# A change to a kernel

A Trainium2 kernel in Tile. Each change is traced through the code before it is run; then its result is given, and at the end why.

## The inputs

From the reference program:

~~~python
D_MODEL = 1024
BATCH = 1
SEQ = 1024
DEPTH = 2
N_MIXERS = 2
CONV_WIDTH = 3
HEAD_DIM = 64
N_Q_HEADS = D_MODEL // HEAD_DIM
N_KV_HEADS = 4
GROUP = N_Q_HEADS // N_KV_HEADS
WINDOW = 128
BLOCK = 128
D_FF = ((8 * D_MODEL // 3 + 255) // 256) * 256
QKV_WIDTH = (N_Q_HEADS + 2 * N_KV_HEADS) * HEAD_DIM
N_CONV_LAYERS = (DEPTH + 1) // 2
N_ATTN_LAYERS = DEPTH // 2
EPS = 1e-6
kernel_name = "hybrid_shortconv_swa_sink_alibi_swiglu"
_drawn_inputs = setup_inputs
def setup_inputs(seed: int = 0) -> dict:
    key = jax.random.key(seed)
    ks = jax.random.split(key, 14)
    f32 = jnp.float32
    d = D_MODEL
    def w(k, shape, fan_in):
        return jax.random.normal(k, shape, f32) * (fan_in ** -0.5)
    return {
        "x": jax.random.normal(ks[0], (BATCH, SEQ, d), f32),
        "conv_w_in": w(ks[1], (N_CONV_LAYERS, d, 3 * d), d),
        "conv_w": w(ks[2], (N_CONV_LAYERS, CONV_WIDTH, d), CONV_WIDTH),
        "conv_w_out": w(ks[3], (N_CONV_LAYERS, d, d), d),
        "attn_w_qkv": w(ks[4], (N_ATTN_LAYERS, d, QKV_WIDTH), d),
        "attn_q_gain": 1.0 + 0.05 * jax.random.normal(ks[5], (N_ATTN_LAYERS, HEAD_DIM), f32),
        "attn_k_gain": 1.0 + 0.05 * jax.random.normal(ks[6], (N_ATTN_LAYERS, HEAD_DIM), f32),
        "attn_sinks": 0.5 * jax.random.normal(ks[7], (N_ATTN_LAYERS, N_Q_HEADS), f32),
        "attn_w_o": w(ks[8], (N_ATTN_LAYERS, N_Q_HEADS * HEAD_DIM, d), N_Q_HEADS * HEAD_DIM),
        "norm_mixer": 1.0 + 0.05 * jax.random.normal(ks[9], (DEPTH, d), f32),
        "norm_ffn": 1.0 + 0.05 * jax.random.normal(ks[10], (DEPTH, d), f32),
        "ffn_w_gate_up": w(ks[11], (DEPTH, d, 2 * D_FF), d),
        "ffn_w_down": w(ks[12], (DEPTH, D_FF, d), D_FF),
    }
def setup_inputs(seed=0):
    import zlib
    import numpy as np
    out = dict(_drawn_inputs(seed))
    spreads = {}
    factors = {'attn_q_gain': 6.288, 'attn_k_gain': 6.275, 'attn_sinks': 200.0}
    for name, (base, spread) in spreads.items():
        noise = np.random.default_rng([zlib.crc32(name.encode()), seed]).standard_normal(out[name].shape)
        drawn = base * np.exp(spread * noise) if base else spread * noise
        out[name] = __import__('jax').numpy.asarray(drawn.astype(out[name].dtype))
    for name, factor in factors.items():
        out[name] = (out[name] * factor).astype(out[name].dtype)
    return out
~~~

## The kernel

This version passes the check below. Parts that the changes do not touch are left out, as marked.

~~~python
import heapq
from collections import deque
from contextlib import ExitStack
from types import SimpleNamespace
import concourse.bass as bass
import concourse.tile as tile
from concourse import mybir
from concourse._compat import with_exitstack
F32 = mybir.dt.float32
F32R = mybir.dt.float32r
AF = mybir.ActivationFunctionType
ALU = mybir.AluOpType
P = 128
D = 1024
T = 1024
NK = D // P
NB = T // P
HD = 64
NH = 16
DFF = 2816
NF = DFF // P
# ... lines 22 to 24 left out
NKV = 4
# ... lines 26 to 28 left out
C_GAIN = 0
# ... lines 30 to 39 left out
SUB = P // 2
# ... lines 41 to 45 left out
KEYS_AS_PAIR = 4
# ... lines 47 to 51 left out
KINDS = 7
SUMS = {2: 3, 3: 0, 5: 2, 6: 1}
GROUP = 4
HALF = T // 2
# ... lines 56 to 61 left out
def trunk_kernel(ctx: ExitStack, tc: tile.TileContext, xT, small, w_in, w_out, w_q, w_v, w_o, w_gu, w_dn, out):
    nc = tc.nc
    sb = ctx.enter_context(tc.tile_pool(name="sb", bufs=1))
    pm = ctx.enter_context(tc.tile_pool(name="pm", bufs=1, space=bass.MemoryType.PSUM))
    dve, act, pool, pe = nc.vector, nc.scalar, nc.gpsimd, nc.tensor
    uid = [0]
    def slot(tag, shape=(P, D), dtype=F32, bufs=1):
        uid[0] += 1
        return sb.tile(list(shape), dtype, tag=tag, name=f"{tag}_{uid[0]}", bufs=bufs)
# ... lines 71 to 74 left out
        return pm.tile([P, 512], F32, tag=tag, name=f"{tag}_{uid[0]}", bufs=4 if tag == "acc" else 1)
    def plain(ap):
        return ap.bitcast(F32)
# ... lines 78 to 107 left out
    def load_w(src, n, hi_eng=act, lo_eng=dve):
# ... lines 109 to 130 left out
    def product(ps, w, operands, n=None):
# ... lines 132 to 138 left out
        for src, c in ps.parts:
# ... lines 140 to 145 left out
        slot(tag, bufs=2)
# ... lines 147 to 156 left out
    def finish_x(stage, m, first, hi_eng=act, ss_eng=pool, parts=1):
# ... lines 158 to 180 left out
        act.activation(y, t, AF.Exp, scale=-0.5)
# ... lines 182 to 195 left out
        ps = bank("P3")
# ... lines 197 to 200 left out
    def token_r_rows():
# ... lines 202 to 204 left out
        hi, lo = slot("G3", dtype=F32R), slot("G4", dtype=F32R)
        m, t, rb = slot("G2"), slot("G5"), slot("G0")
# ... lines 207 to 221 left out
        for src, c in ps.parts:
# ... lines 223 to 225 left out
        ps = Acc()
# ... lines 227 to 231 left out
    def conv_layer(follow):
# ... lines 233 to 247 left out
        ps = bank("P3")
# ... lines 249 to 277 left out
        line = Line()
        at = line.at
        line.end = -2 * 18 * MM
# ... lines 281 to 283 left out
        rows = [None, None]
        r = {}
        def mean():
# ... lines 287 to 323 left out
        plan_ = [("bx", 1), ("bx", 2), ("bx", 3), ("cc", 2), ("bx", 4), ("bx", 5), ("cc", 4), ("bx", 6), ("bx", 7), ("cc", 6)]
# ... lines 325 to 336 left out
        def keep(name, ps, tag, t):
            it = {}
            def copy(i):
                if not it:
                    it["x"] = slot(tag)
                act.copy(it["x"][:, halves[i]], ps.half(i))
# ... lines 343 to 345 left out
        def scale(h, m):
# ... lines 347 to 352 left out
        def part(p, odd, h):
# ... lines 354 to 393 left out
        def taps(j, h, u_of, t):
            w = [cst[:, C_CONV + i * NK + j : C_CONV + i * NK + j + 1] for i in range(NCONV)]
            c = halves[h]
            def first():
# ... lines 398 to 413 left out
        def unit_product(u, k, tag, direct):
# ... lines 415 to 424 left out
            else:
                raw_of = {
# ... lines 427 to 502 left out
        def unit_weights(u, t):
# ... lines 504 to 511 left out
            def first():
# ... lines 513 to 574 left out
        C_OF = {0: (0, 0), 1: (0, 0), 2: (0, 1), 3: (1, 1), 4: (1, 0), 5: (1, 1), 6: (0, 1)}
# ... lines 576 to 580 left out
        def out_product(u, k):
# ... lines 582 to 587 left out
            odd, h = C_OF[k]
            return get, 2 * u + odd, h
        def lead_in(done):
# ... lines 591 to 638 left out
            first = {}
# ... lines 640 to 690 left out
    class Line:
# ... lines 692 to 696 left out
        def at(self, t, f, *args):
            self.n += 1
            heapq.heappush(self.heap, (t, self.n, f, args))
        def work(self, n, f, *args):
            self.parts.append((self.end, f, args))
            self.end += n * MM
# ... lines 703 to 725 left out
    def added_sums(dst, parts, line, t, gap):
        def copy(i):
            if isinstance(parts[i], list):
                for j, part in enumerate(parts[i]):
                    nc.sync.dma_start(dst[i][j], part)
            else:
                nc.sync.dma_start(dst[i], parts[i])
# ... lines 733 to 736 left out
        for i, (to, of) in enumerate(((0, 2), (2, 3), (3, 0), (1, 3))):
# ... lines 738 to 748 left out
    def sums_in_place(it, i=0, n=2):
        raw = it["raw"]
# ... lines 751 to 760 left out
    def split_steps(out_hi, out_lo, raw, lo_eng=dve):
# ... lines 762 to 765 left out
    def split_steps_of_minus(out_hi, out_lo, raw, lo_eng=dve):
# ... lines 767 to 770 left out
    def scheme(line, ring_tags, before=None):
        at = line.at
        units = {}
        def rooms(tags):
# ... lines 775 to 790 left out
        raws = before.raws if before else {"n": 0}
# ... lines 792 to 796 left out
        def split_granule(it, raw_of, n, room, t, lo_eng=dve):
            def hi():
                w, it["tag"] = room()
                it["w"] = w
                raw = raw_of()
                it["steps"] = split_steps(w[:, 0, 0 : n * P], w[:, 1, 0 : n * P], raw, lo_eng)
                it["steps"][0]()
            at(t, hi)
            at(t + 0.8, lambda: it["steps"][1]())
# ... lines 806 to 817 left out
        def ring_granule(n, ops_of, j, bank_of, start, stop, src=None, raw_of=None, room=None, split=True, lo_eng=dve, lead=LEAD):
            it = {}
            t = line.end
            if src is not None:
                at(t - lead - 7.0, load_raw, it, src, n)
                raw_of = lambda: it["raw"]
# ... lines 824 to 835 left out
        return SimpleNamespace(
            units=units,
            rooms=rooms,
            ring=ring,
            raws=raws,
            ring_room=ring_room,
            load_raw=load_raw,
            split_granule=split_granule,
# ... lines 844 to 849 left out
        def put(k, p, src, t, lo_eng=dve, minus=False):
# ... lines 851 to 861 left out
    def channel_mixer(layer, next_stage, src_of, operands, raw_tags, extra_tags, keep_tags, slots, begin_with=(), first_w=None, line=None, lead_in=None, before=None, follow=None):
        line = line or Line()
        at = line.at
# ... lines 865 to 870 left out
        units, rooms, ring, ring_room = tools.units, tools.rooms, tools.ring, tools.ring_room
        load_raw, split_granule, granule_work = tools.load_raw, tools.split_granule, tools.granule_work
# ... lines 873 to 883 left out
                    it["steps"] = split_steps(it["w"].hi[:, c], it["w"].lo[:, c], it["w"].raw[:, c])
# ... lines 885 to 903 left out
        def tail_part(h, m, ks):
# ... lines 905 to 908 left out
            for k in ks:
                def three(k=k):
                    hi, lo = w()
# ... lines 912 to 926 left out
        def tail_done(h, m, t):
            c = slice(h * HALF, h * HALF + HALF)
            aside = layer == 0 and h == 1 and m % 2
            first = (h, aside) not in begun
# ... lines 931 to 951 left out
        def half_chain(h, t):
            v = {}
            def mean():
# ... lines 955 to 958 left out
            def guess():
# ... lines 960 to 972 left out
        def scale(h, m):
            c = slice(h * HALF, h * HALF + HALF)
            g0 = C_GAIN + (1 if layer == 0 else 3) * NK
            g = cst[:, g0 + m : g0 + m + 1]
            dve.scalar_tensor_tensor(X[m][:, c], X[m][:, c], g, units["rows", h], ALU.mult, ALU.mult)
# ... lines 978 to 1019 left out
        for odd in (0, 1):
# ... lines 1021 to 1083 left out
        def unit_product(u, k, tag, direct):
# ... lines 1085 to 1099 left out
            else:
                raw_of = {
# ... lines 1102 to 1190 left out
        def unit_weights(u, t):
# ... lines 1192 to 1198 left out
            def first():
# ... lines 1200 to 1215 left out
        def next_operand(m, h, t):
# ... lines 1217 to 1222 left out
            def lo():
# ... lines 1224 to 1226 left out
            at(t + 0.9, lo)
        def down_product(u, k, granules):
# ... lines 1229 to 1240 left out
            t = line.end
            m, h = {0: (m1, 0), 1: (m1, 0), 2: (m1, 1), 3: (m2, 1), 4: (m2, 0), 5: (m2, 1), 6: (m1, 1)}[k]
            c = slice(h * HALF, h * HALF + HALF)
            op = ALU.subtract if k in (3, 4, 6) else ALU.add
# ... lines 1245 to 1250 left out
            first = (k, u) in ((1, 0), (5, 0))
            def square():
                sq = slot(f"s{h}", (P, HALF)) if first else slot("WL", (P, HALF), bufs=2)
                act.activation(sq, X[m][:, c], AF.Square)
                if first:
# ... lines 1256 to 1259 left out
            if not first:
# ... lines 1261 to 1264 left out
        steady_begins = line.end
        steady(GROUP, 0)
        steady(GROUP, 1)
        begin = line.end + 7 * (NF - GROUP) * unit - 2 * unit
        for u in range(GROUP, NF):
            more = u + 1 < NF
            unit_weights(u, line.end)
# ... lines 1272 to 1288 left out
        if layer == 0:
            first_added_sums(1, line, begin + 10.0, 18.0)
            for i, (u, n) in enumerate(((0, 2), (2, 2), (KEYS_AS_PAIR, 1))):
# ... lines 1292 to 1297 left out
        staging = deque(["G10", "G11"])
        at(begin - 5 * unit, staging.append, "G8")
        at(begin + 8.5, staging.append, "G9")
        def load_hidden(k, i, t, t_split):
            n = min(2, PAIRS - 2 * i)
            it = {}
            def load():
                it["tag"] = staging.popleft()
                it["raw"] = slot(it["tag"], (P, 2, HALF))[:, 0:n]
                nc.sync.dma_start(it["raw"], hidden[layer][i][k, 0:n].rearrange("j p c -> p j c"))
            def hi():
                o = HB[k][i] = slot(slots2[k][i], (P, 2, 2, HALF), F32R)
                split = split_steps_of_minus if k in (4, 6) else split_steps
                it["steps"] = split(o[:, 0:n, 0, :], o[:, 0:n, 1, :], it["raw"])
                it["steps"][0]()
            def lo():
                it["steps"][1]()
                staging.append(it["tag"])
            at(t, load)
            at(t_split, hi)
            at(t_split + 1.2, lo)
        for i, d in enumerate((7.6, 7.0, 4.7, 4.2, 3.2, 1.6)):
            load_hidden(0, i, begin - d * unit, begin - (d - 2.2) * unit)
        for k in range(1, KINDS):
            s = begin + GROUP * down * k
# ... lines 1323 to 1327 left out
        for m, d in ((0, 1.0), (2, 1.5), (1, 2.0), (3, 2.5), (4, 17.0), (6, 20.0), (5, 22.0), (7, 22.5)):
            at(begin + d, load_x, m)
# ... lines 1330 to 1332 left out
        assert abs(line.end - begin - GROUP * down) < 1e-3
        for k in range(1, KINDS):
            if k == KINDS - 1 and next_stage is not None:
                t = line.end
                for i, (m, h) in enumerate([(m, 0) for m in range(NK)] + [(m, 1) for m in range(1, NK, 2)]):
# ... lines 1338 to 1346 left out
    def after_silu(op):
        issue_behind(op, state["silu"], "of use to the attention layer only")
    def attention_layer():
        line = yield
        at = line.at
        begin = line.end
# ... lines 1353 to 1356 left out
        def constants():
            dve.tensor_scalar(sinks, sinks, -1.0, None, ALU.mult)
            dve.scalar_tensor_tensor(qkg, qkg, 1.0 / HD**0.5, cst[:, C_KG : C_KG + 1], ALU.mult, ALU.mult)
# ... lines 1360 to 1364 left out
        def head_mean(st):
            m = slot("hr_m", (P, NB, 2), bufs=2)
            dve.scalar_tensor_tensor(
                m,
                st[:, 0 : 2 * NB].rearrange("p (b h) -> p b h", h=2),
                1.0 / HD,
# ... lines 1371 to 1379 left out
        def head_guess(y, inv):
            act.activation(y, y, AF.Exp, scale=-0.5)
# ... lines 1382 to 1389 left out
        it = {}
# ... lines 1391 to 1393 left out
        def operand_sums(p, tags, t):
            s = {}
            even, odd = 2 * p, 2 * p + 1
            ge, go = (cst[:, C_GAIN + 2 * NK + m : C_GAIN + 2 * NK + m + 1] for m in (even, odd))
            mo = minus_gain[:, odd : odd + 1]
            def first():
                if len(tags) == 2:
                    s["tiles"] = [slot(tag, (P, 2, 2, HALF), F32R) for tag in tags]
                    s["t"] = [a[:, i] for a in s["tiles"] for i in (0, 1)]
                else:
                    s["t"] = [slot(tag, (P, 2, HALF), F32R) for tag in tags]
                summed[p] = s["t"]
                if not workspace:
                    rooms_ = [slot(tag) for tag in ("G7", "G4")]
# ... lines 1408 to 1410 left out
                act.activation(s["b12"], X[even][:, hi_half], AF.Copy, scale=ge)
            def sum_(i):
                raw = s["raw"]
                of, g, less = (
                    (X[even][:, lo_half], ge, s["b12"]),
                    (X[odd][:, hi_half], mo, raw[0]),
                    (X[odd][:, hi_half], go, s["b12"]),
                    (X[odd][:, lo_half], mo, raw[1]),
                )[i]
                dve.scalar_tensor_tensor(raw[i], of, g, less, ALU.mult, ALU.subtract)
            def hi(i):
                act.copy(s["t"][i][:, 0], s["raw"][i])
            def lo(i):
                dve.tensor_tensor(s["t"][i][:, 1], s["raw"][i], plain(s["t"][i][:, 0]), ALU.subtract)
            def store_one(i):
                nc.gpsimd.dma_start(q_ops[p, i], plain(s["t"][i]).rearrange("p j c -> p (j c)"))
            def store(i):
                dst = q_ops[p, 2 * i : 2 * i + 2].rearrange("k p c -> p k c")
                nc.gpsimd.dma_start(dst, plain(s["tiles"][i]).rearrange("p k j c -> p k (j c)"))
            at(t, first)
            for n, i in enumerate((0, 2, 1, 3)):
                at(t + 0.7 + 0.7 * n, sum_, i)
                at(t + 1.45 + 0.7 * n, hi, i)
                at(t + 3.5 + 0.7 * n, lo, i)
            for i in (0, 1) if len(tags) == 2 else range(4):
                at(t + 6.4, store if len(tags) == 2 else store_one, i)
        def project_v(q):
            ps = []
            for i in range(4):
                if i % 2 == 0:
                    pb = bank("acc")
                ps.append(pb[:, (i % 2) * 256 : (i % 2) * 256 + 256])
                t = slice((4 * q + i) * P, (4 * q + i + 1) * P)
                for k in range(NK):
                    wh, wl = it["wv"][k // 4]
                    c = slice((k % 4) * 256, (k % 4) * 256 + 256)
                    pe.matmul(ps[i], xs[k][:, 0, t], wh[:, c], start=k == 0, stop=False)
# ... lines 1448 to 1462 stand in the diff
            copy = act.copy if eng is act else eng.tensor_copy
            copy(wide.rearrange("p (b h d) -> p b h d", b=4, h=2), y.unsqueeze(3).to_broadcast([P, 4, 2, HD]))
        def turn_blocks(pb, wide):
            for b in range(4):
                t = slice(b * P, (b + 1) * P)
# ... lines 1468 to 1473 left out
        def score_buffers():
            g2 = slot("G2")
            s_bufs.append(slot("s0", (P, 2, 2 * P)))
# ... lines 1477 to 1480 left out
        def keys_and_values():
# ... lines 1482 to 1486 left out
            def split_v(q):
                raw = it["wv", q].raw
                hi, lo = (slot(f"G{8 + 2 * i + q}", dtype=F32R) for i in (0, 1))
                dve.tensor_copy(hi, raw)
                dve.tensor_tensor(lo, raw, plain(hi), ALU.subtract)
                it.setdefault("wv", []).append((hi, lo))
            t = begin
# ... lines 1494 to 1501 left out
            def mean():
# ... lines 1503 to 1510 left out
                dve.tensor_scalar(m, it["ps"][:, 0:NB], 1.0 / D, EPS, ALU.mult, ALU.add)
                dve.tensor_scalar(it["eps"], m, EPS, None, ALU.mult)
                rsqrt(it["r"], m, (P, NB))
            def part(g, e, i):
                if g not in kz:
                    kz[g] = pair_slot(f"A{g}"), pair_slot(f"A{g + 2}")
                hi, lo = kz[g]
                raw = key_raw[g]
                rows, rest = (slice(x * HD, (x + 1) * HD) for x in (e, 1 - e))
                if i == 0:
# ... lines 1521 to 1529 stand in the diff
                    it["v", q] = project_v(q)
                line.work(51, f)
            project_values(0)
            line.work(4, mean)
            at(line.end + 0.05, token_rows)
            project_values(1)
            operand_sums(3, ("G8", "G10", "G9", "G11"), line.end + 0.1)
# ... lines 1537 to 1546 left out
        seq = [(KEYS_AS_PAIR, k) for k in KEY_ORDER] + [(u, k) for u in range(NK // 2) for k in QUERY_ORDER]
        n_first = 2 * KINDS
        rooms = {}
        even_raw = {}
        last_raw = {}
        def pair_rooms():
            wr = slot("WR", (P, 2, 4 * P), bufs=2)
            rooms["held"] = slot("WR", (P, 2, HALF), bufs=2)
            rooms["spare"] = slot("WH", (P, 2, HALF), F32R, bufs=2)
            rooms["odd"] = slot("WH", bufs=2)
            wl = [slot("WL", (P, 2, 4 * P), F32R, bufs=2) for _ in range(2)]
            g0, g1 = (slot(f"G{i}", (P, 2, 4 * P)) for i in (0, 1))
            rooms["raws"] = [x[:, i] for x in (wr, g0, g1) for i in (0, 1)]
            rooms["grans"] = wl + [rooms["spare"], slot("G2", (P, 2, 4 * P), F32R)]
            rooms["banks"] = [bank(f"P{i}") for i in range(3)]
# ... lines 1562 to 1568 stand in the diff
                src = {0: w_q[0, u][:, 0], 1: w_q[0, u][:, 1], 4: w_q[1, u][:, 1]}
                src = src[k] if k in src else q_sums[SUMS[k], u][:, 0 : 4 * P]
                nc.sync.dma_start(raw_room(j), src)
            elif j == len(seq):
                nc.sync.dma_start(raw_room(j).rearrange("p (k c) -> p k c", c=P), w_o[0][:, 0 : len(early), :])
        def split_granule(j, hi_eng=dve, lo_eng=pool):
            g, raw = gran_room(j), raw_room(j)
            act.copy(g[:, 0], raw) if hi_eng is act else hi_eng.tensor_copy(g[:, 0], raw)
            lo_eng.tensor_tensor(g[:, 1], raw, plain(g[:, 0]), ALU.subtract)
        def bank_of(u, k):
            four = rooms["banks"]
            return four[2] if k in (4, 5, 6) else four[(u + 1) % 2 if k != 1 else u % 2]
        def raw_of_even(u):
            name = "key" if u == KEYS_AS_PAIR else "query"
            if name not in even_raw:
                even_raw[name] = slot("G3" if u == KEYS_AS_PAIR else "G7")
                if u == KEYS_AS_PAIR:
                    key_raw[0] = even_raw[name]
            return even_raw[name]
        def raw_of_odd(u):
            if u == KEYS_AS_PAIR:
                if 1 not in key_raw:
                    key_raw[1] = slot("G4")
                return key_raw[1], None
            if u + 1 < NK // 2:
                return rooms["odd"], None
# ... lines 1595 to 1598 left out
        def finish(u, k, soon):
            held = lambda i: rooms["held"][:, i]
            even = lambda h: raw_of_even(u)[:, halves_of[h]]
            odd = lambda h: raw_of_odd(u)[0][:, halves_of[h]]
            ps = lambda: bank_of(u, k)
            if k == 0:
                soon(lambda: act.copy(held(1), ps()))
            if k == 5:
                soon(lambda: act.activation(held(0), ps(), AF.Copy, scale=-1.0))
            if k == 2:
                soon(lambda: act.copy(even(1), ps()))
            if k == 6:
                soon(lambda: dve.tensor_tensor(even(1), ps(), even(1), ALU.add))
# ... lines 1612 to 1619 stand in the diff
            return xs[2 * p + (k != 0)][:, :, halves_of[k == 6]]
        def three(j, p, x):
            u, k = seq[j]
            ps, g = bank_of(u, k), gran_room(j)
            c = slice(p * P, (p + 1) * P)
            begin, end = k in (0, 1, 4, 5) and p == 0, p == NK // 2 - 1
            for i, (w, b) in enumerate(((0, 0), (0, 1), (1, 0))):
                pe.matmul(ps, g[:, w, c], x[:, b, :], start=begin and i == 0, stop=end and i == 2, skip_group_check=True)
                yield
        def first_pairs():
            begins = {}
            at(begin + 1.0, pair_rooms)
            s = {}
            def squares(g, h):
                if h == 0:
                    s["side", g] = slot(f"G{5 + g}")
                c = halves_of[h]
                act.activation(s["side", g][:, c], key_raw[g][:, c], AF.Square)
            def stats(g):
                s["st", g] = bank("P3")
                head_stats(s["st", g], s["side", g], 0, NB)
# ... lines 1641 to 1643 left out
            def guess(g):
                s["t", g] = head_guess(s["y", g], None)
            def newton(g):
                head_newton(s["y", g], s["t", g], s["m", g])
            def wide(g, q):
                spread(act, s["side", g][:, halves_of[q]], s["y", g][:, 4 * q : 4 * q + 4, :])
            def rows(g, q):
                s["rows"] = bank("P3")
                turn_blocks(s["rows"], s["side", g][:, halves_of[q]])
            def scale(g, q):
                raw = key_raw[g][:, halves_of[q]]
                dve.scalar_tensor_tensor(raw, raw, qkg, s["rows"], ALU.mult, ALU.mult)
            def all_of(steps):
                for _ in steps:
# ... lines 1658 to 1662 left out
            def stats_work(g):
                line.work(4, stats, g)
                t = line.end
                at(t + 0.1, log, g)
                at(t + 0.9, guess, g)
                at(t + 1.6, newton, g)
                for q in (0, 1):
                    at(t + 2.4 + 0.6 * q, wide, g, q)
# ... lines 1671 to 1724 stand in the diff
                act.activation(t["side"][h], t["raw"][:, h * 512 : h * 512 + 512], AF.Square)
            def stats_of():
                t["st"] = bank(pos["free"])
                for h in (0, 1):
                    head_stats(t["st"], t["side"][h], 4 * h, 4)
            def mean():
                t["m"] = head_mean(t["st"])
                t["y"] = head_log(t["m"])
            def guess():
                t["t"] = head_guess(t["y"], cst[:, C_INVS + 2 * i : C_INVS + 2 * i + 2])
            def newton():
                head_newton(t["y"], t["t"], t["m"])
            def halves(e):
                rows = [slice(0, HD), slice(HD, P)]
                return rows[e], rows[1 - e]
            def raw_half(h, rows):
                return t["raw"][rows, h * 512 : h * 512 + 512].rearrange("p (s q) -> p s q", q=SUB)
            def part_hi(h, e):
                rows, _ = halves(e)
                if h == 0 and e == 0:
# ... lines 1745 to 1756 stand in the diff
                (first + 0.5, [lambda: squares(1)]),
                (1.5 + first, [stats_of, mean]),
                (2 + first, [guess, newton]),
                (rows[0] - 1.5, [lambda: wide_of(0)]),
                (rows[0] - 0.5, [lambda: wide_of(1)]),
                (rows[0], [lambda: rows_of(0)]),
                (rows[1], [lambda: rows_of(1)]),
                (rows[1], [lambda: part_hi(0, 0), lambda: part_hi(0, 1)]),
                (rows[1] + 0.5, [lambda: part_lo(0, 0)]),
                (rows[1] + 1, [lambda: part_lo(0, 1)]),
                (rows[1] + 1.5, [lambda: part_hi(1, 0), lambda: part_hi(1, 1), lambda: part_lo(1, 0)]),
# ... lines 1768 to 1774 stand in the diff
            s = 2 * b + sub
            k0 = max(s - 2, 0) * SUB
            return k0, (s + 1) * SUB - k0
        def scores(i, b):
            hi, lo = kz[i // 4]
            g = i % 2
            ps = bank("P0").rearrange("p (e c) -> p e c", e=2)
            for sub in (0, 1):
# ... lines 1783 to 1786 left out
                pe.matmul(ps[:, sub, 0:n], q, lo[:, g, kc], start=False, stop=True)
            S[i, b] = {"ps": ps}
        def maxima(i, b):
# ... lines 1790 to 1794 left out
            for sub in (0, 1):
                _, n = sub_keys(b, sub)
                end = (3 + sub) * SUB
                live = s[:, sub, end - n : end]
# ... lines 1799 to 1809 left out
                u["live"].append(live)
                u["mx"].append(mx)
        def exponents(i, b):
# ... lines 1813 to 1815 left out
            for sub in (0, 1):
                live = u["live"][sub]
                den = sums[i // 2, b // 4][:, (2 * b + sub) % 8, i % 2 : i % 2 + 1]
                act.activation(live, live, AF.Exp, bias=u["mx"][sub], scale=-1.0, accum_out=den)
# ... lines 1820 to 1827 left out
        def turn_hi(i, b):
            ps = PT[i, b]
            both = slot(f"G{b % 2}", (P, 2, 2, 2, P), F32R)
            f = key_blocks(b)[0]
            act.copy(both[:, 0, f:], ps[:, f:])
            PT[i, b] = (ps, both)
        def turn_lo(i, b):
            ps, both = PT[i, b]
            f = key_blocks(b)[0]
            dve.tensor_tensor(both[:, 1, f:], ps[:, f:], plain(both[:, 0, f:]), ALU.subtract)
        def values(i, b):
# ... lines 1839 to 1844 left out
            for n, kb in enumerate(kbs):
                blk = b - 1 + kb
                first, last = n == 0, n == len(kbs) - 1
                vb = v[blk // 4][:, blk % 4, g].rearrange("p l d -> p (l d)")
                pe.matmul(ps, vb, th[:, kb], start=first, stop=False)
                pe.matmul(ps, vb, tl[:, kb], start=False, stop=last)
            p = i // 2
            if b == 0 and i % 2 == 0:
                if p < 2:
                    for h in (0, 1):
                        O[p, h] = slot(f"G{8 + 2 * p + h}", (P, 2, HALF))
                else:
                    both = slot(("A2", "XS6")[p - 2], (P, 2, 2, HALF))
                    O[p, 0], O[p, 1] = both[:, 0], both[:, 1]
            PV[i, b] = ps
        def keep_o(i, b):
            ps = PV.pop((i, b))
            rows = slice((i % 2) * HD, (i % 2 + 1) * HD)
            o = O[i // 2, b // 4][rows, :, (b % 4) * P : (b % 4 + 1) * P].rearrange("p e (s q) -> p s e q", q=SUB)
            ps = ps.rearrange("p s (e q) -> p s e q", q=SUB)
            act.copy(o, ps[0:HD])
            dve.tensor_tensor(o, ps[HD:P], o, ALU.add)
        def divide_steps(p, h, k):
            it = {}
            def sink():
                t = least[p, h]
                tiles = sinks[:, 2 * p : 2 * p + 2]
                pool.tensor_tensor(t, t, tiles.unsqueeze(1).to_broadcast([P, 8, 2]), ALU.subtract)
                act.activation(t, t, AF.Exp)
                pool.tensor_tensor(sums[p, h], sums[p, h], t, ALU.add)
            def wide():
# ... lines 1876 to 1878 left out
                it["wide"] = slot("s1", (P, HALF))
                spread(pool, it["wide"], d[:, 4 * k : 4 * k + 4, :])
# ... lines 1881 to 1883 left out
            def scale():
                c = slice(k * 2 * P, (k + 1) * 2 * P)
                o = O[p, h][:, :, c].rearrange("p e (s q) -> p s e q", q=SUB)
                dve.tensor_tensor(o, o, it["ps"].rearrange("p (s e q) -> p s e q", s=4, q=SUB), ALU.mult)
            return wide, rows, scale, sink
        due = {}
        divisions = {}
        for p in range(NK // 2):
            for h in (0, 1):
                for k in (0, 1):
                    *steps, sink = divide_steps(p, h, k)
                    divisions[p, h, k] = wide, rows, scale = steps
                    n = 16 * p + 16 + 6 * h + 2 * k
                    if k == 0:
                        due.setdefault(n - 4, []).append(sink)
                    due.setdefault(n - 2, []).append(wide)
                    due.setdefault(n, []).extend([rows, scale])
# ... lines 1901 to 1905 left out
        agenda = {}
        def plan(d, f):
            agenda.setdefault(pos["step"] + d, []).append(f)
        def planned_early():
            for f in agenda.pop(pos["step"] - 0.5, []):
                f()
        def planned():
            for f in agenda.pop(pos["step"], []):
                f()
            pos["step"] += 1
        def step(work, full=True):
# ... lines 1917 to 1920 left out
            def piece():
                next(work, None)
# ... lines 1923 to 1940 left out
        def split_o(i, tag, d):
            o_split[i] = pair_slot(tag)
            for h in (0, 1):
                hi, lo = split_o_half(i, h, pool)
                plan(d + h, hi)
                plan(d + h + 0.5, lo)
        def split_o_half(i, h, lo_eng):
            hi, lo = (o_split[i][:, j, h * HALF : h * HALF + HALF] for j in (0, 1))
            raw = lambda: O[i // 2, h][:, i % 2, :]
            return (
                lambda: act.copy(hi, raw()),
                lambda: lo_eng.tensor_tensor(lo, raw(), plain(hi), ALU.subtract),
            )
        early = list(range(EARLY))
        late = list(range(EARLY, NK))
        def soon(f):
            plan(-0.5 if pos["piece"] == 0 else 0, f)
        loads = [(k, p) for u, k in seq[n_first:] if k in STREAMED for p in range(NK // 2)]
# ... lines 1959 to 1969 stand in the diff
                k, p = loads[n]
# ... lines 1971 to 1985 stand in the diff
                    x = room(used["n"]) if streamed else part_of_x(k, p)
                    steps = three(j, p, x)
                    for i in range(3):
                        next(steps)
                        n += 1
# ... lines 1991 to 1993 left out
                        if i == 2 and p == NK // 2 - 1:
                            finish(u, k, soon)
                            if k == 1:
                                keep_q(2 * u, lambda u=u: raw_of_even(u))
                            if k == 4:
                                raw, side = raw_of_odd(u)
                                keep_q(2 * u + 1, lambda raw=raw: raw, side, later=3 if u + 1 < NK // 2 else 2)
                        if n % 7 in (2, 4, 5, 0):
                            yield
        keys_and_values()
        yield
        E = mybir.EngineType
        with tc.manual_schedule(engines={E.PE, E.Activation, E.DVE, E.Pool, E.SP}):
            rooms["banks"] = [bank("acc") for _ in range(4)]
# ... lines 2008 to 2018 stand in the diff
                for i, n in ((0, 36), (1, 39), (2, 41), (3, 43)):
                    if pos["n"] == n:
                        split_o(i, ("A0", "XS1", "XS3", "XS5")[i], 0)
                step(work)
            run(work)
            pos["values"] = None
            j = len(seq)
            w = SimpleNamespace(hi=gran_room(j)[:, 0], lo=gran_room(j)[:, 1])
# ... lines 2027 to 2029 left out
            for m in range(NK):
                acc = Acc()
                work = product(acc, w, o_split, len(early))
                for k in range(len(early)):
# ... lines 2034 to 2038 left out
                    if m == NK - 1 and k == 0:
                        for t, tag in ((NK - 2, "XS0"), (NK - 1, "XS2")):
                            o_split[t] = pair_slot(tag)
                            for i, f in enumerate(split_o_half(t, 0, dve)):
                                plan(0.5 + i, f)
                        for t, tag in enumerate(("WH", "WL")):
# ... lines 2045 to 2047 left out
                            for i, f in enumerate(split_steps(first_w[t]["w"][:, 0], first_w[t]["w"][:, 1], raw)):
                                plan(1 + t + 0.5 * i, f)
                    step(work, full=(k != REST or m in (2, 5)) and pos["n"] < NU + 3)
                    if m + 1 < NK and k in (1, 2):
                        w_next.split(2 * (k - 1), 2, act, pool)
                run(work)
                plan(0, lambda m=m, acc=acc: add_x(m, acc))
                w = w_next
            assert pos["n"] == NU + 3 and not todo
            while agenda:
# ... lines 2058 to 2060 left out
        for e in (0, 1):
            wide, rows, scale = divisions[NK // 2 - 1, 1, e]
            hi, lo = split_o_half(NK - 2 + e, 1, dve)
            begin_with += [(0.0 + 2.7 * e, wide), (2.6 + 2.5 * e, rows), (2.6 + 2.5 * e, scale), (6.5 + 1.2 * e, hi), (7.5 + 1.2 * e, lo)]
# ... lines 2065 to 2098 left out
def _small(inp):
# ... lines 2100 to 2105 left out
    for s, g in enumerate(gains):
# ... lines 2107 to 2116 left out
    c[:HD, C_HALF] = 1.0
    c[HD:, C_HALF + 1] = 1.0
# ... lines 2119 to 2122 left out
def _layout(inp):
    import numpy as np
    qkv = inp["attn_w_qkv"][0]
    rows = np.arange(NH * HD).reshape(NH, HD)
    q_cols = rows[HEADS].reshape(-1)
    o_rows = rows[HEADS].reshape(NK // 2, 2, 2, HD).transpose(0, 2, 1, 3).reshape(-1)
    qk = np.concatenate([qkv[:, q_cols], qkv[:, NH * HD : NH * HD + 256]], axis=1)
    wv = qkv[:, NH * HD + 256 :]
    return {
# ... lines 2132 to 2135 left out
        "w_q": _pair_tiles(qk).reshape(NK // 2 + 1, 2, P, 2, 4 * P).swapaxes(0, 1).copy(),
# ... lines 2137 to 2142 left out
def kernel(**inputs):
# ... lines 2144 to 2148 left out
    args = [
        nc.dram_tensor(f"in_{n}", arrays[n].shape, mybir.dt.from_np(arrays[n].dtype), kind="ExternalInput").ap()
        for n in _NAMES
    ]
    args.append(nc.dram_tensor("out_0", (D, T), F32, kind="ExternalOutput").ap())
# ... lines 2154 to 2157 left out
~~~

## The check

Each version is built for the chip and then run in the instruction-level simulator with its race detector on. The run must end, and the outputs must be finite and agree with the reference within bounds. A version can fail by a data race, a semaphore race, a deadlock, NaN or inf, wrong values, a read of memory that it has not written, or a refusal by the build. The simulator fills memory that was never written with NaN and refuses most reads of bytes that still belong to an earlier tile. Tile gives a tile its slot at its first write; tiles of one tag take their slots in the order in which the code first writes them, while other ready work may be reordered; a deadlock over slots is found when the kernel is built.

## Change 1, to the kernel above

~~~diff
--- before.py
+++ after.py
@@ -1448,15 +1448,17 @@
                     pe.matmul(ps[i], xs[k][:, 0, t], wl[:, c], start=False, stop=False)
                     pe.matmul(ps[i], xs[k][:, 1, t], wh[:, c], start=False, stop=k == NK - 1)
             return ps
-        def keep_v(q, i):
-            if True:
-                if i == 0:
-                    v.append(slot(f"A{4 + q}", (P, 4, NKV, 2, HD), F32R))
-                ps = it["v", q]
+        def keep_v(q, pair):
+            if pair == 0:
+                v.append(slot(f"A{4 + q}", (P, 4, NKV, 2, HD), F32R))
+            two = []
+            for i in (2 * pair, 2 * pair + 1):
+                src = it["v", q][i].rearrange("p (g d) -> p g d", d=HD)
                 rb = it["r"][:, 4 * q + i : 4 * q + i + 1]
-                hi, lo = v[q][:, i, :, 0, :], v[q][:, i, :, 1, :]
-                src = ps[i].rearrange("p (g d) -> p g d", d=HD)
+                two.append((v[q][:, i, :, 0, :], v[q][:, i, :, 1, :], src, rb))
+            for hi, lo, src, rb in two:
                 act.activation(hi, src, AF.Copy, scale=rb)
+            for hi, lo, src, rb in two:
                 dve.scalar_tensor_tensor(lo, src, rb, plain(hi), ALU.mult, ALU.subtract)
         kz = {}
         def spread(eng, wide, y):
@@ -1521,9 +1523,11 @@
                     act.copy(hi[rows, e, :], raw[rows, :])
                 elif i == 1:
                     dve.tensor_copy(hi[rest, e, :], raw[rows, :])
+                elif i == 2:
+                    eng = dve if (g, e) == (0, 0) else pool
+                    eng.tensor_tensor(lo[rows, e, :], raw[rows, :], plain(hi[rows, e, :]), ALU.subtract)
                 else:
-                    to = rows if i == 2 else rest
-                    dve.tensor_tensor(lo[to, e, :], raw[rows, :], plain(hi[rows, e, :]), ALU.subtract)
+                    act.copy(lo[rest, e, :], plain(lo[rows, e, :]))
             it["part"] = part
             def project_values(q):
                 def f():
@@ -1562,7 +1566,7 @@
         def raw_room(j):
             return rooms["raws"][j % 6 if j < n_first else j % 2]
         def gran_room(j):
-            return rooms["grans"][j % 4 if j < n_first else j % 2]
+            return rooms["grans"][j % 4 if j < n_first - 1 else 2 if j == n_first - 1 else j % 2]
         def load_granule(j):
             if j < len(seq):
                 u, k = seq[j]
@@ -1612,8 +1616,8 @@
             if k == 1:
                 soon(lambda: dve.tensor_tensor(even(0), ps(), held(1), ALU.add))
             if k == 3:
+                soon(lambda: act.activation(odd(0), ps(), AF.Copy, scale=-1.0))
                 soon(lambda: dve.tensor_tensor(odd(1), held(0), ps(), ALU.subtract))
-                soon(lambda: act.activation(odd(0), ps(), AF.Copy, scale=-1.0))
             if k == 4:
                 soon(lambda: dve.tensor_tensor(odd(0), odd(0), ps(), ALU.subtract))
         def part_of_x(k, p):
@@ -1671,54 +1675,63 @@
             def rows_work(g, q):
                 line.work(2, rows, g, q)
                 at(line.end + 0.05, scale, g, q)
+            first = keep_q(0, lambda: raw_of_even(0), steps=True)
             for j in range(n_first):
                 begins[j] = line.end
                 u, k = seq[j]
                 for p in range(NK // 2):
                     line.work(3, of_product, j, p)
+                    if p == 1 and j == 7:
+                        rows_work(0, 0)
+                    if p == 1 and j == 8:
+                        stats_work(1)
+                    if p == 1 and j == 10:
+                        rows_work(1, 1)
+                    if p == 1 and j == 12:
+                        line.work(4, first.stats)
+                        for d, f in ((0.1, first.mean), (0.9, first.guess), (1.6, first.newton), (2.4, first.wide0), (3.0, first.wide1)):
+                            at(line.end + d, f)
+                    if p == 2 and j == 13:
+                        line.work(2, first.rows0)
                 t = line.end
                 finish(u, k, lambda f, t=t: at(t + 0.05, f))
                 if j in (4, 6):
                     g = 0 if j == 4 else 1
                     for h in (0, 1):
                         at(t + 0.8 + 0.65 * h, squares, g, h)
-                if j in (5, 9):
-                    stats_work(0 if j == 5 else 1)
-                if j in (7, 8, 10, 11):
-                    rows_work(j // 10, (j - 7) % 3)
+                if j == 5:
+                    stats_work(0)
+                if j in (7, 9):
+                    rows_work(*{7: (0, 1), 9: (1, 0)}[j])
                 if j == 9:
-                    for i in range(4):
-                        at(t + 0.1 + 0.5 * i, keep_v, 0, i)
-                    for e in (0, 1):
-                        for i, d in enumerate((2.1, 2.1, 3.3, 4.6)):
-                            at(t + d + 3.3 * e, it["part"], 0, e, i)
+                    for i, d in enumerate((0.7, 0.06, 1.6, 3.1)):
+                        at(t + d, it["part"], 0, 0, i)
+                if j == 10:
+                    at(t + 0.8, first.squares1)
                 if j == 11:
-                    s["base"] = t
+                    at(t + 0.75, first.squares0)
+                    at(t + 3.0, keep_v, 0, 0)
             for j in range(n_first + 2):
                 if j < n_first:
                     t = begins[j - 3] + 0.05 if j > 3 else begin + 14.0 + 2.4 * j
-                    at(t, split_granule, j, act, dve)
+                    at(t, split_granule, j, act, pool if j > 10 else dve)
                 if j < 6:
                     at(begin + 2.0 + 1.2 * j, load_granule, j)
                 else:
                     at(begins[j - (6 if j < n_first else 4)] + 0.02, load_granule, j)
             at(begins[n_first - 1] + 0.05, split_granule, n_first, act, dve)
+            at(begins[n_first - 1] + 1.0, split_granule, n_first + 1, act, pool)
             for n in range(4):
                 at(begins[4] + 3.0 * n, load_operand, n)
             at(begins[11] + 0.1, load_operand, 4)
             at(begins[13] + 0.1, score_buffers)
             pos["free"] = "P3"
-            def planned_from(d, f):
-                t = s["base"] + 1.3 * d
-                if t < line.end - 0.2:
-                    at(t, f)
-                else:
-                    agenda.setdefault(max(round((t - line.end) / 0.65) / 2, 0), []).append(f)
-            keep_q(0, lambda: raw_of_even(0), plan_=planned_from)
-        def keep_q(i, raw_of, side=None, later=0, plan_=None):
+            for d, f in ((0, first.hi0), (0, first.hi1), (0.5, first.lo0), (0.5, first.lo1), (1, first.rows1), (2, first.hi2), (2.5, first.hi3), (3, first.lo2), (4, first.lo3)):
+                agenda.setdefault(d, []).append(f)
+        def keep_q(i, raw_of, side=None, later=0, steps=False):
             t = {}
             def squares(h):
-                if h == 0:
+                if "raw" not in t:
                     t["raw"] = raw_of()
                     wide = slot(f"G{5 + i % 2}") if side is None else side
                     t["side"] = [wide[:, h * 512 : h * 512 + 512] for h in (0, 1)]
@@ -1745,12 +1758,34 @@
                     shape = (P, 8, 2, SUB)
                     Q[i] = [slot(f"G{3 + i % 2}", shape, F32R), slot(f"G{5 + i % 2}", shape, F32R)]
                 act.copy(Q[i][h][rows, :, e, :], raw_half(h, rows))
-            def part_lo(h, e):
+            def part_lo(h, e, eng=pool):
                 rows, rest = halves(e)
                 q = Q[i][h]
-                pool.tensor_tensor(q[rest, :, e, :], raw_half(h, rows), plain(q)[rows, :, e, :], ALU.subtract)
+                eng.tensor_tensor(q[rest, :, e, :], raw_half(h, rows), plain(q)[rows, :, e, :], ALU.subtract)
             rows_of = lambda h: scale_rows(t["raw"], t["side"][h], h, bank(pos["free"]))
             wide_of = lambda h: spread(pool, t["side"][h], t["y"][:, 4 * h : 4 * h + 4, :])
+            if steps:
+                shared = lambda h: spread(act, t["side"][h], t["y"][:, 4 * h : 4 * h + 4, :])
+                return SimpleNamespace(
+                    squares1=lambda: squares(1),
+                    squares0=lambda: squares(0),
+                    stats=stats_of,
+                    mean=mean,
+                    guess=guess,
+                    newton=newton,
+                    wide0=lambda: shared(0),
+                    wide1=lambda: shared(1),
+                    rows0=lambda: rows_of(0),
+                    rows1=lambda: rows_of(1),
+                    hi0=lambda: part_hi(0, 0),
+                    hi1=lambda: part_hi(0, 1),
+                    hi2=lambda: part_hi(1, 0),
+                    hi3=lambda: part_hi(1, 1),
+                    lo0=lambda: part_lo(0, 0),
+                    lo1=lambda: part_lo(0, 1, dve),
+                    lo2=lambda: part_lo(1, 0),
+                    lo3=lambda: part_lo(1, 1),
+                )
             first, rows = 1, (4.5, 5.5)
             for d, fs in (
                 (first, [lambda: squares(0)]),
@@ -1768,7 +1803,7 @@
                 (rows[1] + 2.5, [lambda: part_lo(1, 1)]),
             ):
                 for f in fs:
-                    (plan_ or plan)(d + later, f)
+                    plan(d + later, f)
         def key_blocks(b):
             return [1] if b == 0 else [0, 1]
         def sub_keys(b, sub):
@@ -1959,11 +1994,11 @@
         first_rooms = {}
         used = {"n": 0}
         def room(n):
-            if n >= 5 and n < 8:
+            if n >= 4 and n < 8:
                 if n not in first_rooms:
-                    first_rooms[n] = slot(("G10", "G11", "G9")[n - 5], (P, 2, HALF), F32R)
+                    first_rooms[n] = slot(("G8", "G10", "G11", "G9")[n - 4], (P, 2, HALF), F32R)
                 return first_rooms[n]
-            r = n if n < 5 else (n - 8) % 5
+            r = n if n < 4 else (n - 8) % 5
             return xs[2 * r][:, :, hi_half] if r < 4 else rooms["spare"]
         def load_operand(n):
             if n < len(loads):
@@ -1971,15 +2006,17 @@
                 src = q_ops[p, STREAMED.index(k)].rearrange("p (j c) -> p j c", c=HALF)
                 nc.sync.dma_start(plain(room(n)), src)
         def after_use(n):
-            if n < 5:
+            if n < 4:
                 load_operand(n + 8)
+            elif n == 4:
+                load_operand(12)
             elif n >= 8:
                 load_operand(n + 5)
         def work_of_pairs():
             n = 0
             for j in range(n_first, len(seq)):
                 u, k = seq[j]
-                plan(0, lambda j=j: split_granule(j + 1, dve, dve if j < n_first + 2 else pool))
+                plan(0, lambda j=j: split_granule(j + 1, dve, pool) if j > n_first else None)
                 load_granule(j + 2)
                 for p in range(NK // 2):
                     streamed = k in STREAMED
@@ -2008,11 +2045,11 @@
             pos["values"] = rooms["banks"][3]
             for n in (5, 6, 7):
                 load_operand(n)
-            for i in range(4):
-                plan(0.5 * i, lambda i=i: keep_v(1, i))
-            for e in (0, 1):
-                for i, d in enumerate((1.0, 1.0, 2.0, 3.0)):
-                    plan(d + 2 * e, lambda e=e, i=i: it["part"](1, e, i))
+            for d, q, pair in ((0.5, 1, 0), (3, 0, 1), (4, 1, 1)):
+                plan(d, lambda q=q, pair=pair: keep_v(q, pair))
+            for d, g, e in ((1.5, 0, 1), (4.5, 1, 0), (6.5, 1, 1)):
+                for i, dd in enumerate((0, 0, 1, 2.5)):
+                    plan(d + dd, lambda g=g, e=e, i=i: it["part"](g, e, i))
             keep_q(1, lambda: rooms["odd"], later=4)
             work = work_of_pairs()
             for _ in range(NB * (NK - 2)):
~~~

### Trace

1. The hunks, in the diff's order.
 - `keep_v(q, pair)`: handles two blocks per call. It touches `A4`/`A5`, `it["v", q]` (PSUM `acc`) and `it["r"]`.
 - `part(g, e, i)`: i=2 moves to Pool (DVE for (0,0)), and i=3 becomes an ACT copy of `lo[rows]` to `lo[rest]`.
 - `gran_room`: j=13 goes to `grans[2]` instead of `grans[1]`.
 - `finish`, k=3: the two reads of the bank swap order.
 - `first_pairs`: row and statistics work is moved, key parts and `keep_v` calls are moved, and `keep_q(0, steps=True)` is driven by explicit times and by absolute `agenda` keys. Granule 15 is split earlier.
 - `keep_q`: `squares` may start with either half, `part_lo` takes an engine, and a namespace is returned.
 - `room`: n=4 moves from the spare room to `G8`, and `after_use(4)` now loads operand 12.
 - `work_of_pairs`: the first planned split becomes None.
 - Opening of the manual schedule: `keep_v` at 0.5, 3 and 4. Parts (0,1), (1,0) and (1,1) start at 1.5, 4.5 and 6.5.

2. `keep_v`: are all blocks kept, and is `v` in order? The calls are (0,0) at `t + 3.0` after j=11, then (1,0) at 0.5, (0,1) at 3 and (1,1) at 4. `v.append` runs on (0,0) and then on (1,0), so `v[0]` and `v[1]` are right. The `two` list is built before the ACT loop and carries each block's own `rb`. Every DVE subtraction reads the `hi` that its own ACT op wrote. The arithmetic is unchanged.

3. PSUM `acc` has four buffers, and `project_v` takes two per q. `rooms["banks"]` names four more, each given a slot at its first write. q=0 blocks 0 and 1 are freed before the manual region. q=1 blocks 0 and 1 are freed at 0.5, q=0 blocks 2 and 3 at 3, and q=1 blocks 2 and 3 at 4. `bank_of` needs `four[0]` at the first granule. A granule is 12 matmuls, and 21 granules over 48 steps give 5.25 matmuls a step, so a second bank is wanted no earlier than about step 2.3. By then one has been freed. `QUERY_ORDER` and the first step of `values` are left out, so the third and fourth banks cannot be timed exactly. No printed line shows a failure here.

4. `part`, i=3: previously `lo[rest] = raw[rows] - hi[rows]`. Now `lo[rows]` holds that value from i=2, and the ACT copy moves it across partitions. The offsets are 0,0,1,2.5, so i=2 precedes i=3. In `first_pairs` the offsets are 0.7, 0.06, 1.6 and 3.1, so i=1 comes first. It reads only raw, and `kz` is created by whichever call runs first. Pool touches only SBUF. The values hold.

5. When do the moved parts read their raw keys, and who takes that slot next? `part` does `raw = key_raw[g]`, and i=0, 1 and 2 read `raw[rows, :]`. `key_raw[0]` is `slot("G3" if u == KEYS_AS_PAIR else "G7")`, one buffer. `key_raw[1]` is `slot("G4")`. `Q[i] = [slot(f"G{3+i%2}", ...), slot(f"G{5+i%2}", ...)]` puts `Q[0][0]` in `G3` and `Q[1][0]` in `G4`.

6. Case `G4`: the last raw reads are part (1,1,2) at 6.5+1 = 7.5. `keep_q(1, later=4)` first writes `Q[1]` at 5.5+4 = 9.5. Part (1,1,3) at 9 reads only `lo`. The order is sound.

7. Case `G3`: `first.hi0` is `part_hi(0, 0)`, which creates `Q[0]` and issues `act.copy(Q[i][h][rows, :, e, :], ...)`. It stands in `agenda` at key 0. The readers of `key_raw[0]` for e=1 are planned by `(1.5, 0, 1)`: i=0 (ACT) and i=1 (DVE) at 1.5, and i=2 (Pool) at 2.5. Before the change both e=0 and e=1 of g=0 ran after j=9, ahead of any write to `Q[0]`. Now only e=0 does.

8. Could the two sets of keys be on different scales? `plan` uses `pos["step"] + d`. `planned` pops `pos["step"]` and then adds 1, and `planned_early` pops half a step before. Key 0 must be popped, so the step count starts no later than 0. The moved parts are planned before the first `step(work)` and therefore land at 1.5 and 2.5 from that start, behind key 0. `scores(0, b)` also needs `Q[0]`.

9. Consequence: the new `G3` tile needs its slot at `hi0`. The old `G3` tile is released only after all its accessors, including `act.copy(hi[rows, e, :], raw[rows, :])` for (0,1). Engine order is fixed inside `tc.manual_schedule`, which includes Activation. ACT's `hi0` waits for the release, and the release waits for an ACT copy placed behind `hi0`. That is a cycle on one queue, met on every schedule. The build reports such a deadlock over slots.

10. `gran_room(13) = 2`: is `grans[2]` free when granule 13 is split? Its occupants are j=2, 6, 10 and now 13. The split of j=13 is at `begins[13 - 3] + 0.05 = begins[10] + 0.05`. Product 10 is four `line.work(3, ...)` parts from `begins[10]`, so p=1 stands at +3·MM and p=3 beyond +9·MM, with `rows_work(1, 1)` between. `MM` is left out. For any matmul time above about 0.017 µs the split precedes p=1. The tile is the same object, so no slot wait applies, and later parts of product 10 would read granule 13's weights. That is wrong values if the kernel were built. The old `13 % 4 = 1` had occupant 9, which was finished.

11. Granule 15: the split at `begins[13] + 1.0` writes `grans[1]`, whose previous occupant is now j=9, and reads `raws[1]`, loaded at `begins[11]`. It replaces the split dropped at j=14. This closes.

12. `room(4)` in `G8`: its load is at `begins[11] + 0.1`. `after_use(4)` loads 12, and `room(12)` is index 4, the spare, whose last granule is 13. `O[0, 0]` also takes `G8` at its first write. Whether operand 4 is consumed by then depends on `QUERY_ORDER` and `STREAMED`, both left out.

13. `finish`, k=3: `odd(0)` and `odd(1)` are disjoint halves and both only read the bank, so either order gives the same values. `squares(1)` before `squares(0)` is handled by `if "raw" not in t`. `first.rows0` runs after the wide copies are timed.

14. Ranking: the `G3` cycle is met first, at build time, and follows from printed lines alone. The overwrite of `grans[2]` would give wrong values only in a kernel that got built. The forecast is a deadlock over the slot of tag `G3`.

Verdict before the run: it deadlocks (chance of passing: 4 in 100).

### Result

The version deadlocked.

~~~text
DeadlockException: Deadlock detected!
Tile G3_1198_8411 (needed by I-8413, InstTensorCopy from kernel.py::1760) is waiting for a slot of tag 'G3' of pool 'sb' (bufs=1); all of that tag's slots are held by G3_1162_8074.
Tile acc_1193_8397 (needed by I-8439, InstMatmult from kernel.py::1631) is waiting for a slot of tag 'acc' of pool 'pm' (bufs=4); all of that tag's slots are held by acc_1133_7787, acc_1152_7903, acc_1153_7952, acc_1191_8395.
If the tiles on a line above must be live at the same time, raise bufs= for their tag or give some of them another tag.
  line 2191, in kernel: with tile.TileContext(nc) as tc:
~~~

## Trying a fix

Steps 7 to 9 found it: G3_1198_8411 is Q[0][0], I-8413 is hi0, and G3_1162_8074 is key_raw[0]. The acc line likely follows, keep_v standing behind hi0. Part (0, 1) must precede hi0. Step 10's overwrite needs mending too: split 13 after product 10, before load 15.

~~~diff
--- before.py
+++ after.py
@@ -1705,6 +1705,7 @@
                     rows_work(*{7: (0, 1), 9: (1, 0)}[j])
                 if j == 9:
-                    for i, d in enumerate((0.7, 0.06, 1.6, 3.1)):
-                        at(t + d, it["part"], 0, 0, i)
+                    for e in (0, 1):
+                        for i, d in enumerate((0.7, 0.06, 1.6, 3.1)):
+                            at(t + d + 3.3 * e, it["part"], 0, e, i)
                 if j == 10:
                     at(t + 0.8, first.squares1)
@@ -1715,4 +1716,6 @@
                 if j < n_first:
                     t = begins[j - 3] + 0.05 if j > 3 else begin + 14.0 + 2.4 * j
+                    if j == n_first - 1:
+                        t = begins[j - 2] + 0.01
                     at(t, split_granule, j, act, pool if j > 10 else dve)
                 if j < 6:
@@ -2048,5 +2051,5 @@
             for d, q, pair in ((0.5, 1, 0), (3, 0, 1), (4, 1, 1)):
                 plan(d, lambda q=q, pair=pair: keep_v(q, pair))
-            for d, g, e in ((1.5, 0, 1), (4.5, 1, 0), (6.5, 1, 1)):
+            for d, g, e in ((4.5, 1, 0), (6.5, 1, 1)):
                 for i, dd in enumerate((0, 0, 1, 2.5)):
                     plan(d + dd, lambda g=g, e=e, i=i: it["part"](g, e, i))
~~~

All raw reads of key_raw[0] now stand before hi0, so G3 can be released. Split 13 comes after the last part of product 10 and just before load 15 takes raws[1]. No tile is added. The risk is a second slot wait in acc or G8 whose order rests on left-out steps: values may want a fourth bank before keep_v at 4. The printed order makes a pass likelier than not. Chance of passing: 66 in 100.

The patched version passed the check.

The run confirms that the build completes and the check passes, though the patched version was not run on a chip. The patch cures the fault. It gives up the later place of part (0, 1) and holds granule 13's split back from `begins[10]` to `begins[11]`. That second hunk was not tested alone, so its need is not proven. That the restored times of part (0, 1) fall ahead of `hi0` rests on the lines of `Line` that are left out; the pass bears it out. Delaying `hi0` behind the moved reads was not tried, and whether the first `scores` steps leave room for it depends on left-out lines.

## Why change 1 failed

One slot passes to the next tile of its tag only after all accessors of the old tile, and `tc.manual_schedule` fixes the order on each engine. With one buffer, a read of the old tile that stands behind the new tile's first write on one queue can therefore never run. Before the change both halves of group 0 ran after j=9, ahead of `Q[0]`, and that protected these lines.

On a chip. The build stops while the instructions are being ordered, so no program exists and nothing reaches a chip.

The trace in hindsight. The forecast was right. Steps 7 and 9 decided it and hold. Step 8 rests on a guess about the start of `pos["step"]`, since the stepping lines are partly left out; the deadlock bears it out. Step 14 therefore overstates when it says that the `G3` cycle follows from printed lines alone. Step 1 lists as a change that `after_use(4)` now loads operand 12, but the old `load_operand(n + 8)` already loaded it; only the room of operand 4 changed.

Step 3 left `acc` open. It appears in the message, but the patched version leaves the banks and the calls of `keep_v` alone and passes, so it followed from the first cycle.

Step 10 named a second fault, which the failing run could not show because the build stopped. It rests on `MM`, which is left out. The patched version splits granule 13 at `begins[11] + 0.01`, and no run had the old time with the first fault gone. Step 12 left the room of operand 4 open; the patched version keeps that change and passes.

To carry over. When reads of a one-buffer tile are moved later in a manually ordered region, list the next tile of that tag and check that its first write still stands behind every moved read, above all on the same engine.
